# A change to a kernel

A Trainium2 kernel in raw Bass. Each change is traced through the code before it is run; then its result is given, and at the end why.

## The inputs

From the reference program:

~~~python
D_MODEL = 1024
BATCH = 1
SEQ = 512
DEPTH = 1
DEC_BATCH = 1
DEC_SEQ = 1024
PAST_LEN = 128
D_RNN = 1280
N_LRU_BLOCKS = 8
LRU_BLOCK = D_RNN // N_LRU_BLOCKS
LRU_C = 8.0
LRU_CONV_W = 4
LRU_CONV_PAD = (2, 1)
HEAD_DIM = 128
N_HEADS = D_MODEL // HEAD_DIM
N_KV_HEADS = 2
GROUP = N_HEADS // N_KV_HEADS
WINDOW = 128
BLOCK = 128
N_BUCKETS = 32
MAX_DISTANCE = 128
Q_DIM = N_HEADS * HEAD_DIM
KV_DIM = N_KV_HEADS * HEAD_DIM
D_FF = 3 * D_MODEL
FFN_CONV_W = 3
FFN_CONV_PAD = (1, 1)
ALPHA = (2.0 * DEPTH) ** 0.25
BETA = (8.0 * DEPTH) ** -0.25
LN_EPS = 1e-5
NEG_INF = -1e30
SPLIT_SIZES = (D_RNN, D_RNN, Q_DIM, KV_DIM, KV_DIM, D_MODEL, D_MODEL)
SPLIT_IDX = tuple(sum(SPLIT_SIZES[:i + 1]) for i in range(len(SPLIT_SIZES) - 1))
D_IN = sum(SPLIT_SIZES)
V_OFF = 2 * D_RNN + Q_DIM + KV_DIM
kernel_name = "hybrid_rglru_swa_encoder"
~~~

The reference program's inputs, by name, type and shape:

~~~text
x_prompt: float32 [1, 512, 1024]
x_sample: float32 [1, 1024, 1024]
rel_table: float32 [32, 8]
w_in: float32 [1, 1024, 6144]
b_in: float32 [1, 6144]
w_lru_conv: float32 [1, 4, 1280]
b_lru_conv: float32 [1, 1280]
w_rg_a: float32 [1, 2, 8, 160, 160]
b_rg_a: float32 [1, 2, 8, 160]
w_rg_x: float32 [1, 2, 8, 160, 160]
b_rg_x: float32 [1, 2, 8, 160]
lru_lambda: float32 [1, 2, 1280]
w_lru_out: float32 [1, 1280, 1024]
attn_sink: float32 [1, 8]
w_attn_out: float32 [1, 1024, 1024]
w_o: float32 [1, 1024, 1024]
b_o: float32 [1, 1024]
ln1_g: float32 [1, 1024]
ln1_b: float32 [1, 1024]
w_up: float32 [1, 1024, 6144]
b_up: float32 [1, 6144]
w_ffn_conv: float32 [1, 3, 6144]
b_ffn_conv: float32 [1, 6144]
w_down: float32 [1, 3072, 1024]
b_down: float32 [1, 1024]
ln2_g: float32 [1, 1024]
ln2_b: float32 [1, 1024]
~~~

## The kernel

This version passes the check below. Parts that the changes do not touch are left out, as marked.

~~~python
import math
from contextlib import ExitStack, contextmanager
import numpy as np
import concourse.bass as bass
from concourse import mybir
F32 = mybir.dt.float32
F32R = mybir.dt.float32r
ALU = mybir.AluOpType
ACT = mybir.ActivationFunctionType
P = 128
D_MODEL = 1024
KD = D_MODEL // P
# ... lines 13 to 16 left out
HALF = P // REST
RT = BLOCKS + BLOCKS // HALF
HEADS = 8
KV = 2
GROUP = HEADS // KV
D_FF = 3 * D_MODEL
FT = D_FF // P
FG = 4
NG = FT // FG
CH = 512
SLAB = RT * P
GATEW = BLOCK_CH * 4
BAND = 3 * P
# ... lines 30 to 34 left out
SEQS = (1024, 512)
NAMES = ("x_sample", "x_prompt")
TMAX = max(SEQS)
# ... lines 38 to 51 left out
AHEAD = 2
KV_AT = (0, 6 + LEAD + FILLS[0])
FILL_AT = (6 + LEAD, KV_AT[1] + 6 + LEAD)
QKV_GROUP = ((0, 1, 2, 3, 1, 0), (0, 1, 0, 1, 0, 1))
TURN_BANK = (0, 4)
SLABS = {"lru": 28, "attn": FILL_AT[1] + FILLS[1], "y_lru": 8, "y_attn": 8, "w_o": 8, "mlp": NG * 12}
SLABS_SEQ = sum(SLABS.values())
# ... lines 59 to 82 left out
for _q in range(len(SEQS)):
# ... lines 84 to 93 left out
def build(nc, A, out):
    ctx = ExitStack()
    with ctx:
# ... lines 97 to 109 left out
        small = place("small", [P, 240])
        raw = [place(f"raw{i}", [P, SLAB]) for i in range(2)]
# ... lines 112 to 119 left out
        decay_p = small[:, 0:2 * RT]
        decay_n = small[:, 2 * RT:4 * RT]
        q_bias = small[:, 4 * RT:4 * RT + HEADS]
        sm = 4 * RT + HEADS
        conv_c = small[:, 113:113 + RT]
        edge_l = small[:, 113 + RT:113 + 3 * RT]
        edge_r = small[:, 113 + 3 * RT:113 + 4 * RT]
        lam_t = [small[:, 160 + 2 * RT * i:160 + 2 * RT * (i + 1)] for i in range(4)]
        part(at_x)
        narrow = [place(f"X{n}1", [P, KD, SEQS[1]], F32R) for n in "HL"]
        x_in1 = place("x_in1", [P, KD, SEQS[1]])
        part(at_x + 32 * 1024)
        narrow_yr = [place(f"YR{n}1", [P, RT - BLOCKS, SEQS[1]], F32R) for n in "HL"]
# ... lines 133 to 148 left out
        ur = [place("ur0", [P, TMAX])]
# ... lines 150 to 153 left out
        ur.append(place("ur1", [P, TMAX]))
# ... lines 155 to 167 left out
        bias = place("bias", [P, GROUP, BAND])
# ... lines 169 to 183 left out
        AT.append([place(f"AT{n}1", [P, KD, SEQS[1]], F32R) for n in "HL"])
        z_kept = [place(f"z_kept{m}", [P, SEQS[1]]) for m in range(6)]
        wo = [[], [place(f"wo{k}1", [P, 2, D_MODEL], F32R) for k in range(6)]]
        part(at_gs)
        z_kept += [place(f"z_kept{m}", [P, SEQS[1]]) for m in (6, 7)]
        part(at_x + 40 * 1024)
        gate_in.append([place(f"gate_in{i}1", [P, SEQS[1]]) for i in range(2)])
        part(turn)
        acc = place("acc", [P, TMAX // P, D_MODEL])
# ... lines 193 to 201 left out
        eps = small[:, 112:113]
        for i in range(2, 5):
            W.append(place(f"W{i}", [P, 2, D_MODEL], F32R))
        W += lanes
        part(at_v)
        g2 = place("g2", [P, D_MODEL])
        part(at_v + 2 * TMAX * 4)
        b2 = place("b2", [P, D_MODEL])
        part(at_h + 3 * TMAX * 4)
        g1_row = place("g1_row", [P, D_MODEL])
        part(at_h + (FG + 2) * TMAX * 4)
        down_row = place("down_row", [P, D_MODEL])
        b1_row = place("b1_row", [P, D_MODEL])
        for k in range(6):
            part(turn + 64 * 1024 + k * 8192 if k < 2 else at_h + (k - 2) * 8192)
            wo[0].append(place(f"wo{k}", [P, 2, D_MODEL], F32R))
# ... lines 218 to 220 left out
        bo_row = acc[:, TMAX // P - 1, :]
        part(at_w)
        x_tok = [place(f"x_tok{i}", [P, SLAB])[:, 0:D_MODEL] for i in range(4)]
        part(at_gs)
        x1 = [place(f"x1{i}", [P, CH]) for i in range(2)]
        ps = ctx.enter_context(nc.psum_tensor("ps", [P, 8, CH], F32))
# ... lines 227 to 232 left out
        gate_dram = [scratch(f"gate_dram{q}", (16, P, T)) for q, T in enumerate(SEQS)]
        yh_dram = [scratch(f"yh_dram{q}", (RT, P, T)) for q, T in enumerate(SEQS)]
        yl_dram = [scratch(f"yl_dram{q}", (RT, P, T)) for q, T in enumerate(SEQS)]
        ah_dram = [scratch(f"ah_dram{q}", (HEADS, P, T)) for q, T in enumerate(SEQS)]
        al_dram = [scratch(f"al_dram{q}", (HEADS, P, T)) for q, T in enumerate(SEQS)]
        z_dram = scratch("z_dram", (KD, P, SEQS[0]))
# ... lines 239 to 247 left out
        def of_each(name):
            return [sem(f"{name}_{q}") for q in range(len(SEQS))]
# ... lines 250 to 275 left out
        proj_evac = of_each("proj_evac")
# ... lines 277 to 334 left out
        down_added = PerSeq("down_added")
# ... lines 336 to 339 left out
        out_stored = [sem(f"out_stored{i}") for i in range(2)]
        def ln_stat(t):
            return small[:, sm + 8 * t:sm + 8 * t + 8]
# ... lines 343 to 345 left out
        class Order:
            def __init__(self, eng, s):
                self.eng, self.sem, self.count, self.turns = eng, s, 0, 0
            def __call__(self, ins):
                self.count += 1
                ins.then_inc(self.sem, 1)
                self.eng.wait_ge(self.sem, self.turns + self.count)
            @contextmanager
            def loop(self, n, per):
                before = self.count
                with self.eng.Fori(0, n) as i:
# ... lines 357 to 361 left out
        def end_phase(eng, number, wait=True):
            eng.drain().then_inc(phase_end, 1)
            if wait:
                eng.wait_ge(phase_end, 3 * number)
# ... lines 366 to 376 left out
        REST_TILE = HALF
        order_lru = [("u", 0, REST_TILE), ("u", 0, 0), ("u", 0, 1),
                     ("gates", 0, 0), ("g", 0, 0), ("u", 0, 2), ("g", 0, REST_TILE),
                     ("gates", 0, 1), ("g", 0, 1), ("u", 0, 3),
                     ("gates", 0, 2), ("g", 0, 2), ("u", 1, 0),
                     ("gates", 0, 3), ("u", 1, REST_TILE), ("g", 0, 3), ("u", 1, 1),
                     ("gates", 1, 0), ("g", 1, 0), ("u", 1, 2),
                     ("gates", 1, 1), ("g", 1, 1), ("u", 1, 3),
                     ("gates", 1, 2), ("g", 1, 2), ("g", 1, REST_TILE),
                     ("gates", 1, 3), ("g", 1, 3)]
        slab_at = {e: i for i, e in enumerate(order_lru)}
        proj_order = [e for e in order_lru if e[0] != "gates"]
# ... lines 389 to 396 stand in the diff
                else:
                    eng.wait_ge(proj_evac[q], gelu_at[last] + 1)
        def feature_tile(h, jj):
            return BLOCKS + h if jj == REST_TILE else HALF * h + jj
        def behind_gates(h, jj):
            at = slab_at[("gates", h, jj)] + 1
            out = []
            while at < len(order_lru) and order_lru[at][0] != "gates":
                out.append(order_lru[at])
# ... lines 406 to 413 stand in the diff
            return 4 if is_short(T) else 2
        def gate_bank(i, T):
            return 4 + i % 4 if is_short(T) else 4 + 2 * (i % 2)
        def stack_rests(eng, q, T, h, jj):
            eng.wait_ge(u_split[q], channel_at[(h, REST_TILE)] + 1)
            rows = slice(REST * jj, REST * (jj + 1))
            for n, src in enumerate((ur_head, ur_tail, ur_head)):
                eng.dma_start(u_stack[REST * n:REST * (n + 1), 0:T].bitcast(F32), src[rows, 0:T].bitcast(F32)).then_inc(stack_moved[q], 16)
        def move_rest_gates(eng, q, T, h, jj):
            eng.wait_ge(gate_evac[q], 5 * (HALF * h + jj + 1) + gate_banks(T))
            for m in range(4):
                eng.dma_start(sigr[m][REST * jj:REST * (jj + 1), 0:T],
# ... lines 426 to 430 left out
        def store_y(eng, q, T, h, jj):
            tile, number = feature_tile(h, jj), 5 * h + jj
            eng.wait_ge(y_ready[q], number + 2)
            eng.dma_start(yh_dram[q][tile, :, :], tau[number % 2][1][:, 0:T]).then_inc(y_stored[q], 16)
            eng.dma_start(yl_dram[q][tile, :, :], tau[number % 2][0][:, 0:T]).then_inc(y_stored[q], 16)
        with nc.Block() as block:
            @block.sync
            def _(sp):
                def load(s, slot, src, width=D_MODEL):
                    sp.wait_ge(split_done, s + 1)
                    sp.dma_start(raw[slot][:, 0:width], src).then_inc(raw_in[slot], 16)
                def save(s, slot, width=D_MODEL):
# ... lines 443 to 445 left out
                def fetch(free, s, slot, width=D_MODEL):
                    sp.wait_ge(slab_done, free)
                    sp.dma_start(slabs[1][slot][:, :, 0:width].bitcast(F32), w_split[s, :, :, 0:width]).then_inc(w_landed[slot], 16)
                def moves_of_block(q, T, h, jj):
                    if jj == 0:
                        sp.wait_ge(slab_done, first_slab(q, "lru") + slab_at[("gates", h, jj)] + 3)
                        stack_rests(sp, q, T, h, jj + 1)
                        if h:
                            sp.wait_ge(scan_done[q], 2 * REST_TILE + 4)
# ... lines 455 to 457 left out
                T = SEQS[0]
                width_of = [GATEW if e[0] == "gates" else D_MODEL for e in order_lru]
# ... lines 460 to 491 left out
                def load_y(q, T):
                    sp.wait_ge(y_stored[q], 32 * (RT + 1))
                    sp.wait_ge(slab_done, first_slab(q, "y_lru") + 2)
                    for i in range(BLOCKS // 2):
                        for dst, src in zip(X[q], (yh_dram, yl_dram)):
                            for k in (2 * i, 2 * i + 1):
                                sp.dma_start(dst[:, k, 0:T].bitcast(F32), src[q][k, :, :]).then_inc(y_in[i][q], 16)
                    if q:
                        for dst, src in zip(YR[q], (yh_dram, yl_dram)):
                            sp.dma_start(dst[:, :, 0:T].bitcast(F32), src[q][BLOCKS:RT, :, :].rearrange("k p t -> p k t")).then_inc(y_in[4][q], 16)
                two_at_a_time("attn", A["w_qkv_mix"], D_MODEL, D_MODEL)
                two_at_a_time("y_lru", A["w_lru"], SLAB, D_MODEL, lambda: load_y(0, T))
                two_at_a_time("y_attn", A["w_attn"], D_MODEL, SLAB)
# ... lines 505 to 512 left out
                with sp.Fori(0, NG - 1) as i:
# ... lines 514 to 516 left out
                for n in (10, 11):
                    save(s0 + 12 * (NG - 1) + n, SLOT[n])
# ... lines 519 to 522 left out
                T = SEQS[1]
                mlp_end = first_slab(0, "mlp") + 12 * (NG - 1) + 3
                last_gates = None
                for n, (kind, h, jj) in enumerate(order_lru):
                    s = first_slab(1, "lru") + n
# ... lines 528 to 533 left out
                    fetch(free, n, slot_of(1, "lru", n), width_of[n])
# ... lines 535 to 546 left out
                for phase, width in (("attn", D_MODEL), ("y_lru", SLAB), ("y_attn", D_MODEL)):
# ... lines 548 to 567 left out
                with sp.Fori(0, NG - 1) as i:
# ... lines 569 to 571 left out
            def _(pool):
                order = Order(pool, pool_step)
                pool.sem_inc(split_done, 2)
                def split(s, slot, landed, width, saves):
# ... lines 576 to 580 left out
                    order(pool.tensor_scalar(half(0, slot, 0)[:, 0:width], raw[slot][:, 0:width], 1.0, 1.0, ALU.mult, ALU.mult))
                    return pool.tensor_tensor(half(0, slot, 1)[:, 0:width], raw[slot][:, 0:width],
# ... lines 583 to 592 left out
                if True:
                    q, T = 0, SEQS[0]
                    s0 = first_slab(q, "lru")
                    gate = 0
                    for n, (kind, h, jj) in enumerate(order_lru):
                        ins = split(s0 + n, n % 2, 16 * ((s0 + n) // 2 + 1), GATEW if kind == "gates" else D_MODEL,
                                    use(0, "lru", n) - 1)
# ... lines 600 to 605 left out
                    for phase, width in (("attn", D_MODEL), ("y_lru", SLAB), ("y_attn", D_MODEL)):
# ... lines 607 to 613 left out
                    for k in range(KD):
# ... lines 615 to 617 left out
                        elif k < 6:
# ... lines 619 to 622 left out
                        order(pool.tensor_scalar(head, raw[k % 2][:, 0:D_MODEL], 1.0, 1.0, ALU.mult, ALU.mult))
                        pool.tensor_tensor(tail, raw[k % 2][:, 0:D_MODEL], head.bitcast(F32), ALU.subtract).then_inc(split_done, 1)
                        pool.wait_ge(split_done, s0 + k + 3)
                    s0 = first_slab(q, "mlp")
                    def split_mlp(s, n, landed, free, saves):
# ... lines 628 to 633 left out
                        order(pool.tensor_scalar(half(0, slot, 0)[:, 0:D_MODEL], raw[n % 2][:, 0:D_MODEL], 1.0, 1.0, ALU.mult, ALU.mult))
                        pool.tensor_tensor(half(0, slot, 1)[:, 0:D_MODEL], raw[n % 2][:, 0:D_MODEL],
                                           half(0, slot, 0)[:, 0:D_MODEL].bitcast(F32), ALU.subtract).then_inc(split_done, 1)
# ... lines 637 to 646 left out
                    with order.loop(NG - 1, 12) as i:
# ... lines 648 to 651 left out
                q, T = 1, SEQS[1]
# ... lines 653 to 662 left out
            def _(pe):
# ... lines 664 to 666 left out
                def product(group, T, nk, lhs, rhs, ready=None, part=None):
                    last = None
                    for k in part or range(nk):
                        if ready:
                            ready(k)
# ... lines 672 to 682 left out
                    return lambda t, k: half(q, slot, t)[:, k * nk_stride:k * nk_stride + P]
                def x_rhs(t, k, c):
                    return X[q][t][:, k, c * CH:(c + 1) * CH]
                def project(group, T, phase, n, nk=KD, rhs=x_rhs, ready=None, g=0):
                    slab_in(q, phase, n, g)
                    product(group, T, nk, slab_lhs(slot_of(q, phase, n)), rhs, ready).then_inc(slab_done, 1)
                for q, T in enumerate(SEQS):
                    s0 = first_slab(q, "lru")
# ... lines 691 to 697 stand in the diff
                        slab_in(q, "lru", n)
                        if q:
                            pe.wait_ge(stack_in, 16 * (BLOCKS + blk + 1))
                        pe.wait_ge(u_split[q], channel_at[(h, jj)] + 1)
                        pe.wait_ge(stack_moved[q], 48 * (blk + 1))
                        if q == 0 and blk == 0:
                            pe.wait_ge(rel_evac, 1)
                        for m in range(5):
                            first = gate_bank(5 * blk + m, T)
                            pe.wait_ge(gate_evac[q], 5 * blk + m + 1)
                            w = [half(q, slot_of(q, "lru", n), t) for t in range(2)]
# ... lines 709 to 717 left out
                    for e in order_lru[AHEAD if q else 0:]:
                        if e[0] == "gates":
                            gates(e[1], e[2])
                        elif e == order_lru[0]:
# ... lines 722 to 727 left out
                    for m in range(EARLY):
                        if m < 2:
                            group_free(pe, q, 20 + m)
                        else:
                            pe.wait_ge(gate_evac[q], 41 if m == 2 else 40 + gate_banks(T) - 1 if is_short(T) else 42)
                        project(m, T, "attn", m)
                    end_phase(pe, end_of(q, "lru"), wait=False)
# ... lines 735 to 740 left out
                    for kv in range(KV):
# ... lines 742 to 751 left out
                        for n in range(EARLY if kv == 0 else 0, 6):
# ... lines 753 to 755 left out
                            elif kv:
                                pe.wait_ge(qkv_evac[q], 6 * kv + n - 1)
                            elif n == EARLY:
# ... lines 759 to 761 left out
                            project(QKV_GROUP[kv][n], T, "attn", KV_AT[kv] + n)
# ... lines 763 to 768 left out
                        project(2, T, "attn", KV_AT[kv] + 6)
# ... lines 770 to 860 left out
                    for m in range(KD):
                        pe.wait_ge(prod_taken[q], KD + m + 1)
                        project(m % 2, T, "y_attn", m, KD, lambda t, kk, c: AT[q][t][:, kk, c * CH:(c + 1) * CH])
                    s0 = first_slab(q, "w_o")
                    nt = T // P
                    TH = T // 2
# ... lines 867 to 876 left out
                    def turn_back(side, k):
# ... lines 878 to 880 left out
                        for t in range(nt // 2):
                            last = nc.tensor.transpose(ps[:, 4 + 2 * side + k % 2, t * P:(t + 1) * P],
                                                       acc[:, side * nt // 2 + t, k * P:(k + 1) * P], ident[:, :])
# ... lines 884 to 893 left out
                    for tt in range(nt // 2, nt):
# ... lines 895 to 899 left out
                        for k in range(KD):
# ... lines 901 to 903 left out
                            elif k == KD - 1:
                                last.then_inc(mixed_full[q], 1)
                            for kk in (range(sum(turns[:k]), sum(turns[:k + 1])) if turns else ()):
# ... lines 907 to 911 left out
                    def up(g, n):
                        if n < 2:
                            pe.wait_ge(down_added[q], nt * g + n)
                        pe.wait_ge(up_evac[q], 8 * g + n + 1)
                        project(n % 2, T, "mlp", n, g=g)
                    def up_half(n, side):
                        at = side * TH
                        dst = ps[:, 2 * n + at // CH, at % CH:at % CH + TH]
                        slab_in(q, "mlp", n)
                        turns = BACK_AT[1] if n == 1 and side == 0 else ()
                        for k in range(KD):
                            for kk in (range(sum(turns[:k]), sum(turns[:k + 1])) if turns else ()):
# ... lines 924 to 927 left out
                            for i, (wl, xl) in enumerate(((0, 0), (0, 1), (1, 0))):
                                last = nc.tensor.matmul(dst, half(q, SLOT[n], wl)[:, k * P:(k + 1) * P],
# ... lines 930 to 942 left out
                    def down(g, first):
                        for kk in range(FG):
                            for tt in range(first):
                                if kk == 0:
                                    if tt >= 2:
                                        pe.wait_ge(up_evac[q], 8 * g + 7 + tt)
                                    else:
                                        pe.wait_ge(down_added[q], nt * g + 1)
# ... lines 951 to 953 left out
                                elif kk == FG - 1:
                                    last.then_inc(down_full[q], 1)
                        for tt in range(first, nt):
                            if tt >= 4:
                                pe.wait_ge(down_added[q], nt * g + tt - 2)
                            elif tt >= 2:
                                pe.wait_ge(up_evac[q], 8 * g + 7 + tt)
                            for kk in range(FG):
# ... lines 962 to 964 left out
                                elif kk == FG - 1:
# ... lines 966 to 974 left out
                    down(0, 4)
                    with pe.Fori(0, NG - 2) as i:
                        for n in range(2 * FG):
                            up(i + 1, n)
                        down(i + 1, 4)
                    for n in range(2 * FG):
                        up(NG - 1, n)
                    down(NG - 1, nt // 4 + 1)
# ... lines 983 to 992 stand in the diff
                order = Order(act, act_step)
                A1 = nc.scalar.activation
                def psum(group, T):
                    return ps[:, 2 * group:2 * group + T // CH, :].rearrange("p a b -> p (a b)")
                def gate_psum(i, T):
                    first = gate_bank(i, T)
                    return ps[:, first:first + T // CH, :].rearrange("p a b -> p (a b)")
                def load_x(q, first=0, end=KD // 2):
                    for i in range(first, end):
                        act.dma_start(x_in[q][:, 2 * i:2 * i + 2, 0:SEQS[q]],
                                      A[f"xT{q}"][2 * i:2 * i + 2, :, :].rearrange("k p t -> p k t")).then_inc(x_landed[i], 16)
                def head_of_x(q, k):
                    act.wait_ge(x_landed[k // 2], 16 * (q + 1))
                    A1(X[q][0][:, k, 0:SEQS[q]], x_in[q][:, k, 0:SEQS[q]], ACT.Copy).then_inc(x_head_done, 1)
# ... lines 1007 to 1012 left out
                for q, T in enumerate(SEQS):
                    for s, n in ((gate_evac, gate_banks(T)), (rest_moved, 64), (y_stored, 32)):
                        act.sem_inc(s[q], n)
                    if q == 0:
# ... lines 1017 to 1020 left out
                        A1(lam_t[1], lam_t[0], ACT.Exp, scale=-1.0).then_inc(exp_lam, 1)
                    def make_constants():
                        act.wait_ge(rel_mm, 1)
                        A1(rel_row[:, :], ps[0:HEADS, 7, :], ACT.Copy).then_inc(rel_evac, 1)
                        act.wait_ge(rel_evac, 1)
                        act.dma_start(rel_rows[:, :], rel_row[:, :]).then_inc(rel_saved, 16)
                    def repeat_rows():
                        act.dma_start(rel_dram[:, :, :], bass.AP(rel_rows.tensor, 0, [[RELW, HEADS], [0, P], [1, RELW]])).then_inc(rel_stored, 16)
                    s0 = first_slab(q, "lru")
# ... lines 1030 to 1043 stand in the diff
                        if last is not None and last >= 0:
                            act.wait_ge(y_ready[q], last + 2)
                        take_projection(("g", h, jj), gelu_gr[:, 0:T] if jj == REST_TILE else side(gelu_g, jj, T),
                                        ACT.Gelu_apprx_tanh, col("b_g", feature_tile(h, jj)))
                    def take(kind, h, jj):
                        take_channels(h, jj) if kind == "u" else take_gelu(h, jj)
                    def decays(h, jj, r):
                        n, tile = 5 * h + jj, feature_tile(h, jj)
                        for d in range(2):
                            act.wait_ge(y_stored[q], 32 * n)
                            A1(tau[n % 2][d][:, 0:T], r[d], ACT.Tanh, scale=decay_n[:, bass.ds(d * RT + tile, 1)]).then_inc(decay_done[q], 1)
                        for d in range(2):
                            act.wait_ge(decay_done[q], 6 * n + d + 1)
                            A1(r[d], r[d], ACT.Exp, scale=decay_p[:, bass.ds(d * RT + tile, 1)]).then_inc(decay_done[q], 1)
                        for d in range(2):
                            act.wait_ge(decay_done[q], 6 * n + d + 3)
                            if d and jj < REST_TILE and not is_short(T):
                                act.wait_ge(rest_moved[q], 64 * (HALF * h + jj + 2))
                            A1(square(d, T), r[d], ACT.Square).then_inc(decay_done[q], 1)
                    def roots(h, jj):
                        n = 5 * h + jj
# ... lines 1065 to 1070 stand in the diff
                    if q == 0:
                        make_constants()
                    take("u", 0, 1)
                    if q == 0:
                        act.wait_ge(rel_saved, 16)
                        act.wait_ge(consts_ready, 3)
                    for h in range(2):
                        for jj in range(HALF):
                            blk = HALF * h + jj
                            last = side_user(h, jj, T)
                            for m in range(4):
# ... lines 1082 to 1084 left out
                                A1(side(sig[m], jj, T), gate_psum(5 * blk + m, T), ACT.Sigmoid,
                                   bias=col("b_gate", 8 * m + blk)).then_inc(gate_evac[q], 1)
                            act.wait_ge(slab_done, s0 + slab_at[("gates", h, jj)] + 3)
                            act.wait_ge(rest_moved[q], 64 * (blk + 1))
                            if h and jj == 0:
                                roots(0, REST_TILE)
                            A1(sig_rest[:, 0:T], gate_psum(5 * blk + 4, T), ACT.Sigmoid,
                               bias=col("b_gate_rest", blk)).then_inc(gate_evac[q], 1)
# ... lines 1093 to 1100 left out
                            if h and jj == 0:
                                store_y(act, q, T, 0, REST_TILE)
                            if h == 0 and jj == HALF - 1:
                                take("u", 1, REST_TILE)
# ... lines 1105 to 1112 left out
                        decays(h, REST_TILE, [r[:, 0:T] for r in sigr[0:2]])
                        if h == 0:
                            take("u", 1, 1)
                        else:
                            roots(1, REST_TILE)
                            store_y(act, q, T, 1, HALF - 1)
                    def evict(kv, n):
# ... lines 1120 to 1126 left out
                        src = psum(QKV_GROUP[kv][n], T)
                        if n >= 2:
                            A1(qkv[g % 2][:, 0:T], src, ACT.Identity, scale=SCALE,
                               bias=q_bias[:, GROUP * kv + n - 2:GROUP * kv + n - 1]).then_inc(qkv_evac[q], 1)
                        else:
                            A1(qkv[g % 2][:, 0:T], src, ACT.Identity,
                               bias=col("b_qkv", 10 - 2 * n + kv)).then_inc(qkv_evac[q], 1)
# ... lines 1134 to 1140 left out
                    store_y(act, q, T, 1, REST_TILE)
                    end_phase(act, end_of(q, "lru"))
# ... lines 1143 to 1146 left out
                    def mix_gate(m, slab, src):
# ... lines 1148 to 1150 left out
                        A1(mix_out[m % 2][:, 0:T], src, ACT.Identity, bias=col("b_mix", m)).then_inc(mix_taken[q], 1)
# ... lines 1152 to 1156 left out
                    for kv in range(KV):
# ... lines 1158 to 1160 left out
                        act.dma_start(bias[:, :, :], bass.AP(rel_dram.tensor, kv * GROUP * P * RELW + P - 1,
# ... lines 1162 to 1164 left out
                        mix_gate(LEAD_AT[kv], s0 + KV_AT[kv] + 6, psum(2, T))
# ... lines 1166 to 1170 left out
                        def exps(n):
                            lo, hi = max(0, n - 1), min(nb, n + 2)
                            blk = kv * nb + n
                            stat = small[:, sm + 24 * (blk % 2):sm + 24 * (blk % 2) + 24]
                            act.wait_ge(shift_ready[q], blk + 1)
                            for hd in range(GROUP):
                                A1(probs[blk % 2][:, hd, 0:(hi - lo) * P], probs[blk % 2][:, hd, 0:(hi - lo) * P], ACT.Exp,
                                   bias=stat[:, 4 + hd:5 + hd], accum_out=stat[:, 8 + hd:9 + hd]).then_inc(act_step, 1)
                                order.count += 1
                            A1(stat[:, 12:16], stat[:, 16:20], ACT.Exp).then_inc(exp_done[q], 1)
                        def fills(n):
                            return [MIX_AT[kv] + f for f in range(n * per_block, min(FILLS[kv], (n + 1) * per_block))]
                        def heads_of(n):
# ... lines 1184 to 1188 left out
                            for i in range(hi - lo):
                                act.wait_ge(probs_turned[q], before + i + 1)
                                A1(PTH[:, i, :], ps[:, 4 + i, :], ACT.Copy).then_inc(pt_head[q], 1)
                            for m in fills(n):
                                half = (m - MIX_AT[kv]) % per_block
                                mix_gate(m, s0 + FILL_AT[kv] + m - MIX_AT[kv],
                                         psum(1, T) if per_block == 1 else ps[:, 2 + half, :])
# ... lines 1196 to 1198 left out
                            A1(AOH[blk % 3][:, :], ps[:, 7, :], ACT.Copy).then_inc(ao_head[q], 1)
                        def store(n):
                            blk = kv * nb + n
                            act.wait_ge(ao_split[q], blk + 1)
                            for dst, src in ((ah_dram[q], AOH), (al_dram[q], AOL)):
                                act.dma_start(dst[GROUP * kv:GROUP * (kv + 1), :, n * P:(n + 1) * P].rearrange("h p t -> p h t"),
                                              src[blk % 3][:, :].bitcast(F32).rearrange("p (h t) -> p h t", h=GROUP)).then_inc(ao_stored[blk % 3][q], 16)
# ... lines 1206 to 1221 left out
                    for dst, src in zip(YR[q], (yh_dram, yl_dram)) if q == 0 else ():
                        act.dma_start(dst[:, :, 0:T].bitcast(F32), src[q][BLOCKS:RT, :, :].rearrange("k p t -> p k t")).then_inc(y_in[4][q], 16)
# ... lines 1224 to 1226 left out
                    def load_attention(i):
                        for dst, src in zip(AT[q], (ah_dram, al_dram)):
                            act.dma_start(dst[:, 2 * i:2 * i + 2, 0:T].bitcast(F32),
                                          src[q][2 * i:2 * i + 2, :, :].rearrange("k p t -> p k t")).then_inc(at_in[q], 16)
                    def sigmoid(i):
                        act.wait_ge(gate_loaded[i % 2][q], 16 * (i // 2 + 1))
                        A1(gate_in[q][i % 2][:, 0:T], gate_in[q][i % 2][:, 0:T], ACT.Sigmoid).then_inc(gate_ready[q], 1)
# ... lines 1234 to 1253 left out
                    TH = T // 2
# ... lines 1255 to 1263 left out
                    def normalise_token_tile(tt):
                        stat = ln_stat(tt % 4)
                        act.wait_ge(norm_ready[q], tt + 1)
                        A1(acc[:, tt, :], acc[:, tt, :], ACT.Identity, scale=stat[:, 3:4],
                           bias=stat[:, 4:5]).then_inc(normed[q], 1)
                    def take_back(half):
                        for k in range(KD):
# ... lines 1271 to 1274 left out
                            A1(x1[g % 2][:, 0:TH], ps[:, 4 + 2 * half + k % 2, 0:TH], ACT.Identity, scale=col("ln1_g", k),
                               bias=col("ln1_b", k)).then_inc(x1_made[q], 1)
                    for tt in range(nt):
# ... lines 1278 to 1282 left out
                        A1(ln_stat(tt % 4)[:, 2:3], ln_stat(tt % 4)[:, 1:2], ACT.Sqrt).then_inc(std_ready[q], 1)
# ... lines 1284 to 1286 left out
                    for dst, name in ((g1_row, "ln1_g"), (b1_row, "ln1_b"), (down_row, "b_down")):
                        act.dma_start(dst[:, :], A[name].partition_broadcast(P)).then_inc(rows_in[q], 16)
# ... lines 1289 to 1291 left out
                    with act.Fori(0, NG) as g:
                        for n in range(FG):
                            for k, dst in enumerate((v_raw, g_raw)):
                                act.wait_ge(slab_done, s0 + 12 * g + 2 * n + k + 3)
                                act.wait_ge(conv_done[q], 2 * FG * g + 2 * n + k + 1)
                                A1(dst[:, 1:T + 1], psum(k, T), ACT.Identity,
                                   bias=col("b_up", FT * k + FG * g + n)).then_inc(up_evac[q], 1)
                            act.wait_ge(conv_done[q], 2 * FG * g + 2 * n + 4)
                            A1(g_conv[:, 0:T], g_conv[:, 0:T], ACT.Gelu_apprx_tanh).then_inc(gelu_done[q], 1)
                    act.dma_start(g2[:, :], A["ln2_g"].partition_broadcast(P)).then_inc(affine_in[q], 16)
                    if q + 1 < len(SEQS):
                        load_x(q + 1)
                    act.wait_ge(h_split[q], FG * NG)
                    act.dma_start(b2[:, :], A["ln2_b"].partition_broadcast(P)).then_inc(affine_in[q], 16)
                    if q + 1 < len(SEQS):
                        for k in range(KD):
# ... lines 1308 to 1314 stand in the diff
                        order(A1(squares[:, :], acc[:, tt, :], ACT.Square, bias=stat[:, 1:2], accum_out=stat[:, 4:5]))
                        A1(stat[:, 2:3], stat[:, 4:5], ACT.Sqrt, scale=1.0 / D_MODEL, bias=eps).then_inc(std2[q], 1)
                        if tt:
                            store_out(tt - 1)
# ... lines 1319 to 1325 stand in the diff
                    end_phase(act, end_of(q, "mlp"), wait=False)
            @block.vector
            def _(dve):
                order = Order(dve, dve_step)
                V = nc.vector
                def psum(group, T):
                    return ps[:, 2 * group:2 * group + T // CH, :].rearrange("p a b -> p (a b)")
                def tell(ins, s, value):
                    ins.then_inc(s, 1)
# ... lines 1335 to 1367 left out
                def tail_of_x(q, k):
                    dve.wait_ge(x_head_done, KD * q + k + 1)
                    tell(V.tensor_tensor(X[q][1][:, k, 0:SEQS[q]], x_in[q][:, k, 0:SEQS[q]], X[q][0][:, k, 0:SEQS[q]].bitcast(F32),
                                         ALU.subtract), x_split, KD * q + k + 1)
                for q, T in enumerate(SEQS):
                    for s, n in ((scan_done, 2), (y_ready, 1)):
                        dve.sem_inc(s[q], n)
                    if q == 0:
                        for k in range(KD):
                            tail_of_x(0, k)
                        dve.wait_ge(cols_in, 16)
                        order(V.memset(eps, EPS))
                    s0 = first_slab(q, "lru")
# ... lines 1381 to 1387 stand in the diff
                        for k, to, at in ((1, slice(1, T), slice(0, T - 1)), (0, slice(2, T), slice(0, T - 2)),
                                          (3, slice(0, T - 1), slice(1, T))):
                            ins = V.scalar_tensor_tensor(out=dst[:, to], in0=src[:, at], scalar=col("conv_w", RT * k + tile),
                                                         in1=dst[:, to], op0=ALU.mult, op1=ALU.add)
                            if k < 3:
                                order(ins)
                            else:
                                tell(ins, raw_read[q], number + 1)
                    def split_channels(h, jj):
                        src, head, tail = (ur[h], ur_head, ur_tail) if jj == REST_TILE else (u[jj % 2], u_head, u_tail)
                        order(V.tensor_copy(head[:, 0:T], src[:, 0:T]))
                        tell(V.tensor_tensor(tail[:, 0:T], src[:, 0:T], head[:, 0:T].bitcast(F32), ALU.subtract),
# ... lines 1400 to 1409 left out
                    def recur(h, jj, r, i, gate, between=lambda: None):
# ... lines 1411 to 1419 left out
                        dve.wait_ge(proj_evac[q], gelu_at[("g", h, jj)] + 1)
# ... lines 1421 to 1431 left out
                    convolve(0, REST_TILE)
                    split_channels(0, REST_TILE)
# ... lines 1434 to 1436 left out
                    for h in range(2):
                        for jj in range(HALF):
# ... lines 1439 to 1445 left out
                            if blk == HALF - 1:
                                convolve(1, REST_TILE)
                                split_channels(1, REST_TILE)
# ... lines 1449 to 1453 left out
                        decay_steps(h, REST_TILE, r_i[0:2], r_i[2:4], ur[h])
                        if h == 0:
                            convolve(1, 1)
                        recur(h, REST_TILE, r_i[0:2], r_i[2:4], gelu_gr[:, 0:T], split_next if h == 0 else (lambda: None))
                    end_phase(dve, end_of(q, "lru"))
# ... lines 1459 to 1461 left out
                    for s, n in ((prod_taken, 2), (mix_split, 2), (conv_done, 2), (down_added, 1)):
                        dve.sem_inc(s[q], n)
                    nb = T // P
                    for kv in range(KV):
# ... lines 1466 to 1486 left out
                        def shift(n):
# ... lines 1488 to 1491 left out
                            stat = small[:, sm + 24 * (blk % 2):sm + 24 * (blk % 2) + 24]
# ... lines 1493 to 1495 left out
                            for hd in range(GROUP):
                                dve.wait_ge(scores_full[q], GROUP * blk + hd + 1)
                                tell(V.tensor_tensor_reduce(out=probs[blk % 2][:, hd, 0:w], in0=ps[:, hd % 2, 0:w],
                                                            in1=bias[:, hd, off:off + w], scale=1.0, scalar=NEG,
                                                            op0=ALU.add, op1=ALU.max, accum_out=stat[:, hd:hd + 1]),
                                     scores_out[q], GROUP * blk + hd + 1)
                            order(V.tensor_tensor(stat[:, 0:4], stat[:, 0:4], sink, ALU.max))
                            order(V.tensor_tensor(stat[:, 16:20], sink, stat[:, 0:4], ALU.subtract))
                            tell(V.tensor_scalar(stat[:, 4:8], stat[:, 0:4], -1.0, None, ALU.mult), shift_ready[q], blk + 1)
                        def normalise(n):
# ... lines 1506 to 1508 left out
                            stat = small[:, sm + 24 * (blk % 2):sm + 24 * (blk % 2) + 24]
                            dve.wait_ge(exp_done[q], blk + 1)
                            order(V.tensor_tensor(stat[:, 8:12], stat[:, 8:12], stat[:, 12:16], ALU.add))
                            order(V.reciprocal(stat[:, 20:24], stat[:, 8:12]))
                            for hd in range(GROUP):
                                ins = V.tensor_scalar(probs[blk % 2][:, hd, 0:w], probs[blk % 2][:, hd, 0:w],
                                                      stat[:, 20 + hd:21 + hd], None, ALU.mult)
# ... lines 1516 to 1540 left out
                    for m in range(KD):
# ... lines 1542 to 1546 left out
                        tell(V.tensor_tensor(gated[:, 0:T], psum(m % 2, T), gate_in[q][m % 2][:, 0:T], ALU.mult),
                             prod_taken[q], m + 3)
                    s0 = first_slab(q, "y_attn")
                    for m in range(KD):
# ... lines 1551 to 1553 left out
                        tell(V.tensor_tensor(mixed, psum(m % 2, T), mixed, ALU.mult), prod_taken[q], KD + m + 3)
# ... lines 1555 to 1563 left out
                    def statistics(src, stat, stats6, announce, value):
                        for half in range(2):
                            order(V.bn_stats(stats6[:, 6 * half:6 * half + 6], src[:, CH * half:CH * (half + 1)]))
                        order(V.bn_aggr(stat[:, 0:2], stats6))
                        tell(V.tensor_scalar(stat[:, 1:2], stat[:, 1:2], EPS, None, ALU.add), announce, value)
                    def scale_and_shift(stat, announce, value):
                        order(V.reciprocal(stat[:, 3:4], stat[:, 2:3]))
                        tell(V.scalar_tensor_tensor(out=stat[:, 4:5], in0=stat[:, 0:1], scalar=-1.0, in1=stat[:, 3:4],
                                                    op0=ALU.mult, op1=ALU.mult), announce, value)
                    stats6 = small[:, sm + 48:sm + 60]
                    s0 = first_slab(q, "w_o")
                    nt = T // P
                    TH = T // 2
# ... lines 1577 to 1580 left out
                    def add_residual(tt):
# ... lines 1582 to 1586 left out
                        tell(V.tensor_tensor(acc[:, tt, :], x_tok[tt % 4],
# ... lines 1588 to 1591 left out
                        statistics(acc[:, tt, :], ln_stat(tt % 4), stats6, var_ready[q], tt + 1)
# ... lines 1593 to 1621 left out
                    def pair(g, n):
                        for k, (src, dst) in enumerate(((v_raw, v_conv), (g_raw, g_conv))):
                            tile = FT * k + FG * g + n
                            dve.wait_ge(up_evac[q], 2 * FG * g + 2 * n + k + 3)
                            order(V.tensor_scalar(dst[:, 0:T], src[:, 0:T], col("fconv_w", tile), col("fconv_b", tile),
                                                  ALU.mult, ALU.add))
                            order(V.scalar_tensor_tensor(out=dst[:, 0:T], in0=src[:, 1:T + 1], scalar=col("fconv_w", 2 * FT + tile),
                                                         in1=dst[:, 0:T], op0=ALU.mult, op1=ALU.add))
                            tell(V.scalar_tensor_tensor(out=dst[:, 0:T], in0=src[:, 2:T + 2], scalar=col("fconv_w", 4 * FT + tile),
                                                        in1=dst[:, 0:T], op0=ALU.mult, op1=ALU.add),
# ... lines 1632 to 1644 left out
                    def add_down(g, tt):
                        bank = 2 * ((tt + 2) % 4)
                        wait_down(g, tt)
                        tell(V.tensor_tensor(acc[:, tt, :], ps[:, bank:bank + 2, :].rearrange("p a b -> p (a b)"), acc[:, tt, :], ALU.add),
                             down_added[q], nt * g + tt + 2)
                    def start_sum(tt):
                        order(V.scalar_tensor_tensor(out=acc[:, tt, :], in0=acc[:, tt, :], scalar=ALPHA, in1=g1_row[:, :],
                                                     op0=ALU.mult, op1=ALU.mult))
                        order(V.tensor_tensor(acc[:, tt, :], acc[:, tt, :], down_row[:, :], ALU.add))
# ... lines 1654 to 1663 left out
                    pair(0, 3)
                    for tt in range(nt):
                        add_down(0, tt)
                    with order.loop(NG - 2, FG * 6) as i:
                        for n in range(FG):
                            pair(i + 1, n)
                        for tt in range(nt):
                            add_down(i + 1, tt)
# ... lines 1672 to 1687 stand in the diff
                        tell(V.scalar_tensor_tensor(out=row, in0=row, scalar=stat[:, 3:4], in1=b2[:, :], op0=ALU.mult, op1=ALU.add),
                             out_ready[q], tt + 1)
                    end_phase(dve, end_of(q, "mlp"), wait=False)
def pt_before(n, nb):
    return sum(min(nb, i + 2) - max(0, i - 1) for i in range(n))
def pt_count(blocks, nb):
    return blocks // nb * pt_before(nb, nb) + pt_before(blocks % nb, nb)
def bucket_onehot():
# ... lines 1696 to 1704 left out
def kernel(**inputs):
# ... lines 1706 to 1729 left out
    up = up.reshape(2, NG, FG, P, D_MODEL).transpose(1, 2, 0, 3, 4).reshape(NG, 2 * FG, P, D_MODEL)
    down = a["w_down"][0].reshape(NG, FG, P, D_MODEL)
# ... lines 1732 to 1746 left out
    arrays = {
        "w_u": slabs(tiles(w_in[:, :D_RNN]).reshape(D_MODEL, D_RNN)),
        "w_g": slabs(tiles(w_in[:, D_RNN:q0]).reshape(D_MODEL, D_RNN)),
        "w_gate": gate_rows(main), "w_gate_rest": np.tile(gate_rows(rest), (1, 3, 1)),
        "w_qkv_mix": np.concatenate(w_qkv_mix), "w_attn": slabs(a["w_attn_out"][0]), "w_lru": w_lru,
        "w_out": a["w_o"][0].reshape(KD, P, D_MODEL), "w_mlp": np.concatenate([up, down], axis=1).reshape(NG * 12, P, D_MODEL),
# ... lines 1753 to 1764 left out
    outs = [nc.dram_tensor(f"y{q}", (T, D_MODEL), F32, kind="ExternalOutput").ap() for q, T in enumerate(SEQS)]
    build(nc, aps, outs)
    r = run_bass_kernel_spmd(nc, [arrays], core_ids=[0])
    y = {name: r.results[0][f"y{q}"].reshape(1, T, D_MODEL) for q, (name, T) in enumerate(zip(NAMES, SEQS))}
    return y["x_prompt"], y["x_sample"]
~~~

## The check

Each version is built for the chip and then run in the instruction-level simulator with its race detector on. The run must end, and the outputs must be finite and agree with the reference within bounds. A version can fail by a data race, a semaphore race, a deadlock, NaN or inf, wrong values, a read of memory that it has not written, or a refusal by the build. The simulator fills memory that was never written with NaN and refuses most reads of bytes that still belong to an earlier tile.

## Change 1, to the kernel above

~~~diff
--- before.py
+++ after.py
@@ -389,8 +389,10 @@
         proj_at = {e: i for i, e in enumerate(proj_order)}
         gelu_at = {e: i for i, e in enumerate([e for e in order_lru if e[0] == "g"])}
         channel_at = {e[1:]: i for i, e in enumerate([e for e in order_lru if e[0] == "u"])}
+        def group_of(q, p):
+            return p % 2 + (2 if q and p < AHEAD else 0)
         def group_free(eng, q, p):
-            if p >= 2:
+            if p >= (2 + AHEAD if q else 2):
                 last = proj_order[p - 2]
                 if last[0] == "u":
                     eng.wait_ge(raw_read[q], channel_at[last[1:]] + 1)
@@ -406,8 +408,15 @@
                 at += 1
             return out
         phases = ["lru", "attn", "mlp"]
-        def out_before(q):
-            return sum(T // P // 2 for T in SEQS[:q])
+        def out_row(q, tt):
+            last = SEQS[q] // P - 1
+            if tt in (0, last):
+                return raw[0][:, 0:D_MODEL]
+            return raw[1][:, 0:D_MODEL] if tt == last - 1 else acc[:, tt - 1, :]
+        def out_sem(q, tt):
+            return out_stored[0 if tt in (0, SEQS[q] // P - 1) else 1]
+        def out_count(q):
+            return 2 * (q + 1), sum(T // P - 2 for T in SEQS[:q + 1])
         def end_of(q, phase):
             return q * len(phases) + phases.index(phase) + 1
         def gate_banks(T):
@@ -691,7 +700,7 @@
                     def proj(e, ready=None):
                         p, n = proj_at[e], slab_at[e]
                         group_free(pe, q, p)
-                        project(p % 2, T, "lru", n, ready=ready)
+                        project(group_of(q, p), T, "lru", n, ready=ready)
                     def gates(h, jj):
                         n = slab_at[("gates", h, jj)]
                         blk = HALF * h + jj
@@ -983,10 +992,11 @@
                     if q + 1 < len(SEQS):
                         q += 1
                         for n in range(AHEAD):
-                            pe.wait_ge(down_added[q - 1], nt * NG + n)
-                            project(n, SEQS[q], "lru", n,
+                            pe.wait_ge(down_added[q - 1], nt * NG - 2 + n)
+                            project(group_of(q, n), SEQS[q], "lru", n,
                                     ready=lambda k: pe.wait_ge(x_split, KD * q + k + 1))
                         q -= 1
+                        pe.wait_ge(down_added[q], nt * NG + 1)
                     end_phase(pe, end_of(q, "mlp"), wait=False)
             @block.scalar
             def _(act):
@@ -1030,14 +1040,14 @@
                     def take_projection(e, dst, func, b):
                         n = proj_at[e]
                         act.wait_ge(slab_done, s0 + slab_at[e] + 3)
-                        A1(dst, psum(n % 2, T), func, bias=b).then_inc(proj_evac[q], 1)
+                        A1(dst, psum(group_of(q, n), T), func, bias=b).then_inc(proj_evac[q], 1)
                     def take_channels(h, jj):
                         e, k = ("u", h, jj), HALF * h + jj
                         tile = feature_tile(h, jj)
                         act.wait_ge(slab_done, s0 + slab_at[e] + 3)
                         if jj < REST_TILE and k >= 2:
                             act.wait_ge(input_gated[q], 5 * ((k - 2) // HALF) + (k - 2) % HALF + 1)
-                        A1((ur[h] if jj == REST_TILE else u[jj % 2])[:, 0:T], psum(proj_at[e] % 2, T), ACT.Identity,
+                        A1((ur[h] if jj == REST_TILE else u[jj % 2])[:, 0:T], psum(group_of(q, proj_at[e]), T), ACT.Identity,
                            scale=col("conv_w", 2 * RT + tile), bias=conv_c[:, tile:tile + 1]).then_inc(conv_begun[q], 1)
                     def take_gelu(h, jj):
                         last = 5 * (h - 1) + HALF if jj == REST_TILE else side_user(h, jj, T)
@@ -1065,6 +1075,8 @@
                         for d in range(2):
                             act.wait_ge(q_ready[q], 2 * n + d + 1)
                             A1(tau[n % 2][d][:, 0:T], tau[n % 2][d][:, 0:T], ACT.Sqrt).then_inc(root_done[q], 1)
+                    if q:
+                        act.wait_ge(out_stored[1], 16 * out_count(0)[1])
                     take("u", 0, REST_TILE)
                     take("u", 0, 0)
                     stack_rests(act, q, T, 0, 0)
@@ -1308,7 +1320,7 @@
                             head_of_x(q + 1, k)
                     def store_out(tt):
                         act.wait_ge(out_ready[q], tt + 1)
-                        act.dma_start(out[q][tt * P:(tt + 1) * P, :], raw[tt % 2][:, 0:D_MODEL]).then_inc(out_stored[tt % 2], 16)
+                        act.dma_start(out[q][tt * P:(tt + 1) * P, :], out_row(q, tt)).then_inc(out_sem(q, tt), 16)
                     for tt in range(nt):
                         stat = small[:, sm + 8 * (tt % 2):sm + 8 * (tt % 2) + 8]
                         act.wait_ge(mean2[q], tt + 1)
@@ -1319,7 +1331,7 @@
                     store_out(nt - 1)
                     if q + 1 == len(SEQS):
                         for k in range(2):
-                            act.wait_ge(out_stored[k], 16 * (out_before(q) + nt // 2))
+                            act.wait_ge(out_stored[k], 16 * out_count(q)[k])
                     if q == 0:
                         for slot in range(2, 5):
                             act.wait_ge(w_saved[slot], 16 * TOTAL[0][slot])
@@ -1381,7 +1393,7 @@
                     def convolve(h, jj):
                         number, tile = channel_at[(h, jj)], feature_tile(h, jj)
                         dst = ur[h] if jj == REST_TILE else u[jj % 2]
-                        src = psum(proj_at[("u", h, jj)] % 2, T)
+                        src = psum(group_of(q, proj_at[("u", h, jj)]), T)
                         dve.wait_ge(conv_begun[q], number + 1)
                         order(V.tensor_tensor(dst[:, 0:2], dst[:, 0:2], edge_l[:, 2 * tile:2 * tile + 2], ALU.subtract))
                         order(V.tensor_tensor(dst[:, T - 1:T], dst[:, T - 1:T], edge_r[:, tile:tile + 1], ALU.subtract))
@@ -1672,16 +1684,24 @@
                     for n in range(FG):
                         pair(NG - 1, n)
                     dve.wait_ge(affine_in[q], 32)
-                    for tt in range(nt):
+                    def last_sum(tt):
                         stat = small[:, sm + 8 * (tt % 2):sm + 8 * (tt % 2) + 8]
-                        row = raw[tt % 2][:, 0:D_MODEL]
                         bank = 2 * ((tt + 2) % 4)
                         wait_down(NG - 1, tt)
                         tell(V.tensor_tensor_reduce(out=acc[:, tt, :], in0=ps[:, bank:bank + 2, :].rearrange("p a b -> p (a b)"),
                                                     in1=acc[:, tt, :], scale=1.0, scalar=0.0, op0=ALU.add, op1=ALU.add,
                                                     accum_out=stat[:, 0:1]), down_added[q], nt * (NG - 1) + tt + 2)
                         tell(V.tensor_scalar(stat[:, 1:2], stat[:, 0:1], -1.0 / D_MODEL, None, ALU.mult), mean2[q], tt + 1)
-                        dve.wait_ge(out_stored[tt % 2], 16 * (out_before(q) + tt // 2))
+                    last_sum(0)
+                    for tt in range(nt):
+                        stat = small[:, sm + 8 * (tt % 2):sm + 8 * (tt % 2) + 8]
+                        row = out_row(q, tt)
+                        if tt + 1 < nt:
+                            last_sum(tt + 1)
+                        if tt in (0, nt - 1):
+                            dve.wait_ge(out_stored[0], 16 * (2 * q + (tt > 0)))
+                        elif tt == nt - 2 and q:
+                            dve.wait_ge(out_stored[1], 16 * out_count(0)[1])
                         order(V.scalar_tensor_tensor(out=row, in0=acc[:, tt, :], scalar=stat[:, 1:2], in1=g2[:, :], op0=ALU.add, op1=ALU.mult))
                         dve.wait_ge(std2[q], tt + 1)
                         order(V.reciprocal(stat[:, 3:4], stat[:, 2:3]))
~~~

### Trace

1. The diff, hunk by hunk.
 - `group_of` moves projections p = 0, 1 of sequence 1 to PSUM groups 2, 3. `group_free` exempts p < 4 there.
 - `out_row`, `out_sem` and `out_count` replace `out_before`: output rows in `raw[0]`, `raw[1]` and `acc[:, tt - 1, :]`, semaphores `out_stored[0..1]`.
 - `proj`, the early projections of the PE, `take_projection`, `take_channels` and `convolve` use `group_of`. The PE thresholds become `nt * NG - 2 + n`, plus a trailing wait for `nt * NG + 1`.
 - ScalarE: a wait on `out_stored[1]` before the first `take` of sequence 1; new store source and semaphore; new final counts.
 - VectorE: `last_sum` is split out and runs one row ahead; the `out_stored` waits are new.

2. PSUM under the early projections. Sequence 0 has T = 1024, so nt = 8. Final sums read `bank = 2 * ((tt + 2) % 4)`: tt = 4 reads banks 4, 5; tt = 5 banks 6, 7; tt = 6 banks 0, 1; tt = 7 banks 2, 3. With T = 512 a group is one bank: group 2 is bank 4 and group 3 is bank 6.
 `down_added` starts at 1, and last-group tile tt brings it to `nt * (NG - 1) + tt + 2`. At tt = 4 that is nt*NG - 2, the threshold for n = 0. At tt = 5 it is nt*NG - 1, the threshold for n = 1. Each early bank has therefore been read before it is overwritten. The PE issues these after all down products, and the Trainium skill's TensorE page states that matmuls start and complete in program order.

3. Can p = 2, 3, now without `group_free`, overwrite banks 0 and 2? Their last readers are tt = 6 and tt = 7. The added `pe.wait_ge(down_added[q], nt * NG + 1)` after `q -= 1` uses sequence 0, and nt*NG + 1 is the count after tt = 7. The PE reaches p = 2 later, so both banks are free. p = 4 waits for p = 2, which shares group 0; p = 5 waits for p = 3, which shares group 1. Closed.

4. Do the gates of sequence 1 collide with groups 2 and 3? `gate_bank` is 4 + i % 4, so m = 0 writes bank 4 and m = 2 writes bank 6. `gate_evac` starts at 4, so it alone blocks neither. However, `gates(0, 0)` first waits for `u_split[q]` at `channel_at[(0, 0)] + 1` = 2.
 p = 0 is `("u", 0, REST_TILE)` and p = 1 is `("u", 0, 0)`. VectorE's printed start convolves and splits the rest tile; the second split, counted by the 2, needs the convolved `u`. `convolve` reads PSUM after `conv_begun`, so ScalarE's read has ended too. Both banks are free when the gates start. The producers and both readers use the same `group_of`, so no reader looks at the old bank.

5. The lookahead on VectorE, stat slots. At iteration tt, `last_sum(tt + 1)` writes columns 0 and 1 of slot (tt + 1) % 2, last used by row tt - 1. Row tt - 1 waited for `std2` at tt, which follows ScalarE's Square (reader of column 1) and Sqrt. VectorE's own read of column 1 went through `order`. Its last instruction reads column 3, which `last_sum` does not write.
 ScalarE's Sqrt of row tt + 1 writes column 2, read earlier by the reciprocal of row tt - 1. ScalarE waits for `mean2` at tt + 2, told after that ordered reciprocal. Slots are sound.

6. Can the lookahead deadlock? For tt = 0: sums 0 and 1 give `mean2` 1 and 2; ScalarE does row 0, giving `std2` 1; VectorE finishes row 0 and tells `out_ready` 1. ScalarE's iteration 1 runs Square and Sqrt, then `store_out(0)`. A middle trip, tt = 4: `last_sum(5)` needs the down product of tile 5, whose PSUM turn needs tile 1, summed long ago. Last trip, tt = 7: no `last_sum`, `std2` 8 comes from iteration 7 of ScalarE, whose closing `store_out(6)` needs only `out_ready` 7. No cycle.

7. Overwriting `acc` rows. Row tt (1 to 5 in sequence 0) lands in acc row tt - 1. Its readers were Square of row tt - 1 (covered by `std2` at tt) and the ordered first multiply of row tt - 1. The store of row tt - 1 reads row tt - 2 or `raw[0]`, so it is elsewhere. Later sums write rows tt + 1 and up, above every row being stored. Each is written in full before `out_ready` releases its store.

8. Counts on `out_stored`. Sequence 0: rows 0, 7 on semaphore 0 and rows 1 to 6 on semaphore 1, so 32 and 96. Sequence 1 (nt = 4): rows 0, 3 and rows 1, 2. `out_count(1)` is (4, 8), which matches final totals 64 and 128.
 VectorE waits on semaphore 0 at 0 and 16 in sequence 0, at 32 and 48 in sequence 1; each covers exactly the previous store of `raw[0]`, and the next is not issued until after the wait.

9. Could VectorE's wait for 96 at sequence 1, tt = 2 be met partly by row 1's store there? The Trainium skill's DMA page warns that DMAs sharing a semaphore can fill a count between them. Here ScalarE waits for `16 * out_count(0)[1]` = 96 before any work of sequence 1, when only the six stores exist. So row 1's increment comes after 96 is complete, and the wait cannot be met early.

10. Lifetime of `acc` beyond sequence 0. Its stores now read `turn` memory after VectorE has finished, and that region is reused. ScalarE's first writes (`take("u", 0, REST_TILE)`) follow the 96 wait. VectorE's first writes wait for `conv_begun`, and `stack_rests` waits for `u_split`, both behind it. Early SP fetches go to weight slabs; their placements, and Pool's lines for sequence 1, are left out, so nothing printed puts them on `acc`. `raw[1]`'s store of row 6 is in the same 96.

11. `raw[0]` at sequence 0, tt = 0: `last_sum(1)` has consumed products needing the final down slabs, so Pool's splits have read `raw`. The write is safe. Operand kinds and shapes (`[P, 1024]` fp32 in SBUF, one PSUM input) stay legal, and no allocation grows.

12. Weighing: no fault appears in the printed lines. The riskiest new access is the DMA reading `acc` while sequence 1 begins; `act.wait_ge(out_stored[1], 16 * out_count(0)[1])` closes it. The remaining doubt is in unseen SP and Pool lines. A pass is the forecast.

Verdict before the run: it passes the check (chance of passing: 79 in 100).

### Result

The version passed the check. It also gave the right result on a Trainium2 chip.

## Why change 1 passed

A near version failed with a semaphore race:

~~~text
SemaphoreRace: Pool (I-2153) clears semaphore 234:down_added from 49 to 0 and is not ordered after PE (I-9279)'s wait for it >= 48, which this update can make false again: on hardware the wait may pass before that, after it, or never.
~~~

From that version to this one:

~~~diff
--- before.py
+++ after.py
@@ -393,8 +393,5 @@
             return p % 2 + (2 if q and p < AHEAD else 0)
         def group_free(eng, q, p):
-            if q and p < 2 + AHEAD:
-                nt = SEQS[q - 1] // P
-                eng.wait_ge(down_added[q - 1], nt * (NG - 1) + nt - 2 + p)
-            elif p >= 2:
+            if p >= (2 + AHEAD if q else 2):
                 last = proj_order[p - 2]
                 if last[0] == "u":
@@ -996,8 +993,9 @@
                         q += 1
                         for n in range(AHEAD):
-                            group_free(pe, q, n)
+                            pe.wait_ge(down_added[q - 1], nt * NG - 2 + n)
                             project(group_of(q, n), SEQS[q], "lru", n,
                                     ready=lambda k: pe.wait_ge(x_split, KD * q + k + 1))
                         q -= 1
+                        pe.wait_ge(down_added[q], nt * NG + 1)
                     end_phase(pe, end_of(q, "mlp"), wait=False)
             @block.scalar
@@ -1687,7 +1685,6 @@
                         pair(NG - 1, n)
                     dve.wait_ge(affine_in[q], 32)
-                    for tt in range(nt):
+                    def last_sum(tt):
                         stat = small[:, sm + 8 * (tt % 2):sm + 8 * (tt % 2) + 8]
-                        row = out_row(q, tt)
                         bank = 2 * ((tt + 2) % 4)
                         wait_down(NG - 1, tt)
@@ -1696,4 +1693,10 @@
                                                     accum_out=stat[:, 0:1]), down_added[q], nt * (NG - 1) + tt + 2)
                         tell(V.tensor_scalar(stat[:, 1:2], stat[:, 0:1], -1.0 / D_MODEL, None, ALU.mult), mean2[q], tt + 1)
+                    last_sum(0)
+                    for tt in range(nt):
+                        stat = small[:, sm + 8 * (tt % 2):sm + 8 * (tt % 2) + 8]
+                        row = out_row(q, tt)
+                        if tt + 1 < nt:
+                            last_sum(tt + 1)
                         if tt in (0, nt - 1):
                             dve.wait_ge(out_stored[0], 16 * (2 * q + (tt > 0)))
~~~

The easiest break is the lifetime of `down_added[0]`. With nt = 8 and NG = 6 it ends at 49. Projections p = 2, 3 of sequence 1 write groups 0 and 1, which the final sums of tt = 6, 7 read, so the PE must first see 48 and 49.

The near version placed those waits in `group_free`. For p = 2 it waited for 8·5 + 8 − 2 + 2 = 48, and for p = 3 for 49. Both calls come from sequence 1's loop over `order_lru[AHEAD if q else 0:]`, after the PE's `end_phase(pe, end_of(q, "mlp"), wait=False)`. The message names a PE wait for >= 48 that Pool's clear from 49 to 0 is not ordered after; by that value it is p = 2's. The clearing code is left out; likely it follows the phase end.

Here `pe.wait_ge(down_added[q], nt * NG + 1)` waits for 49 before that `end_phase`, and `group_free` no longer touches the semaphore. The early waits, 46 and 47, also precede it. So one line frees banks 0 to 3 and keeps the PE's last wait ahead of its phase signal. The rule, that a clear must be ordered after every wait it can make false, comes from the message.

The trace in hindsight. The forecast was right. Step 3 decided it, but only as PSUM protection; no step asked whether `down_added` is cleared after the phase, which is where the near version failed.

Step 9, "before any work of sequence 1": false. `load_x(q + 1)` and `head_of_x(q + 1, k)` run in sequence 0's tail, before the 96 wait. Its conclusion about the shared count stands, since no output store of sequence 1 is among them.

Step 10, "ScalarE's first writes" follow the 96 wait: this holds for the reused `turn` region it speaks of; read as all of ScalarE's writes for sequence 1 it would be false for the same reason.

Step 10 rested on left-out SP and Pool lines and placements; the pass settles that doubt.

To carry over. When waits on a per-sequence semaphore are moved to guard work of the next sequence, check that each still runs before its engine's `end_phase` signal, because the semaphore may be cleared after it, as well as that its count frees the bank.
